# A change to a kernel

A Trainium2 kernel in raw Bass. Each change is traced through the code before it is run; then its result is given, and at the end why.

## The inputs

From the reference program:

~~~python
D_MODEL = 1024
BATCH = 1
SEQ = 256
DEPTH = 2
N_HEADS = 16
HEAD_DIM = D_MODEL // N_HEADS
N_KV_GROUPS = 4
HEADS_PER_GROUP = N_HEADS // N_KV_GROUPS
N_BRANCH = 3
CMP_LEN = 32
CMP_STRIDE = 16
CMP_HIDDEN = 4 * HEAD_DIM
SLC_LEN = 64
SLC_TOP_N = 16
WINDOW = 512
Q_BLOCK = 64
D_FF = 2816
CONV_WIDTH = 3
RMS_EPS = 1e-6
NEG_INF = -1e30
FORCE_SCORE = 1e30
CHUNK = 64
D_RWKV = D_MODEL // 2
RWKV_HEAD = 64
RWKV_HEADS = D_RWKV // RWKV_HEAD
LORA_W = 64
LORA_A = 64
LORA_V = 32
LORA_G = 160
RWKV_GN_EPS = 64e-5
D_MLSTM = D_MODEL // 2
MLSTM_HEADS = 4
MLSTM_HEAD = D_MLSTM // MLSTM_HEADS
CONV_W = 4
MLSTM_NORM_EPS = 1e-5
D_FF_2 = ((8 * D_MODEL // 3 + 255) // 256) * 256
NORM_EPS = 1e-6
HALF = 0.5
RW_SPLITS = (D_RWKV, D_RWKV, D_RWKV, LORA_W, LORA_A, LORA_G)
ML_SPLITS = (D_MLSTM, D_MLSTM, D_MLSTM, D_MLSTM, MLSTM_HEADS, MLSTM_HEADS)
N_RW_IN = 3 * D_RWKV + LORA_W + LORA_A + LORA_G
N_ML_IN = 4 * D_MLSTM + 2 * MLSTM_HEADS
N_GATE = 2 * D_MODEL
def setup_inputs(seed=0):
    out = dict(first_inputs(seed))
    for name, value in second_inputs(seed + 1).items():
        if name != "x":
            out[name + "_2"] = value
    return out
def setup_inputs(seed=0):
    import zlib
    import numpy as np
    out = dict(_drawn_inputs(seed))
    spreads = {}
    factors = {'kv_ada_b': 7.822,
     'rw_w_up_2': 3.368,
     'rw_a0_2': 4.443,
     'rw_k_k_2': 2.786,
     'rw_gn_w_2': 4.45,
     'rw_gn_b_2': 8.0,
     'vres_bias_2': 64.0,
     'ml_conv_b_2': 8.0,
     'ml_i_bias_2': 64.0,
     'ml_norm_w_2': 4.163,
     'ffn2_norm_2': 2.909,
     'vres_down_2': 8.0,
     'vres_up_2': 8.0}
    for name, (base, spread) in spreads.items():
        noise = np.random.default_rng([zlib.crc32(name.encode()), seed]).standard_normal(out[name].shape)
        drawn = base * np.exp(spread * noise) if base else spread * noise
        out[name] = jnp.asarray(drawn.astype(out[name].dtype))
    for name, factor in factors.items():
        out[name] = (out[name] * factor).astype(out[name].dtype)
    return out
~~~

## The kernel

This version passes the check below. Parts that the changes do not touch are left out, as marked.

~~~python
from contextlib import ExitStack
import numpy as np
import concourse.bass as bass
from concourse import mybir
P = 128
TOK = 256
D = 1024
KC = D // P
TILE_COLS = 256
TILE = KC * TILE_COLS
RING = 3
SLOTS = 3
HALF = TILE // 2
# ... lines 14 to 17 left out
NH, NG, DH = 16, 4, 64
N_CMP, CMP_LEN, CMP_STRIDE = 15, 32, 16
MOD_COLS = 72 + 72 + 16
ADA_TILES = MOD_COLS * P // TILE_COLS
# ... lines 22 to 55 left out
    "half": dict(update=4), "ffn": dict(tile=FFN_TILES, half=2 * FFN_TILES, front=HALVES, ffn=1, sums=1),
    "conv": dict(tile=12, half=24, front=12), "lin4": dict(tile=4, half=8, pre=1, sums=1),
    "kv": dict(tile=10, half=20, front=10), "nsa": dict(tile=5, half=10, front=5),
# ... lines 59 to 63 left out
    def __init__(self, kind, at, mod=None, gain=None, source=None, rhs=None, layer=None, riders=()):
        self.kind, self.mod, self.gain, self.source, self.rhs, self.layer = kind, mod, gain, source, rhs, layer
        self.riders = list(riders)
        self.tile, self.half, self.front = at["tile"], at["half"], at["front"]
        self.norm, self.pre, self.turn, self.sums = at["norm"], at["pre"], at["turn"], at["sums"]
        self.post, self.update, self.ffn, self.branch = at["post"], at["update"], at["ffn"], at["branch"]
        self.scaled = at["scaled"]
# ... lines 71 to 74 left out
RIDER_AT = []
# ... lines 76 to 78 left out
def make_plan():
# ... lines 80 to 86 left out
        st, weights = plan[-1], USES[kind].get("tile", 0)
        st.tiles, n = [], at["tile"]
# ... lines 89 to 98 left out
        st.ada = len(RIDER_AT)
# ... lines 100 to 116 left out
    for layer in range(2):
        add("norm", mod=None, gain=f"ffn1{layer}")
        add("ffn")
        add("half")
        add("norm", mod=None, gain=f"mix{layer}")
# ... lines 122 to 124 left out
        add("lin4", rhs="u")
        add("resid")
        add("norm", mod=None, gain=f"ffn2{layer}")
        add("ffn")
        add("half")
    add("final", mod=None, gain="final")
    return plan, at
PLAN, TOTAL = make_plan()
# ... lines 133 to 138 stand in the diff
    return 2.0 ** (-8.0 * (head + 1) / NH)
def split_halves():
    out, run = [], 0
    for st in PLAN:
        n = USES[st.kind].get("half", 0)
        out += [(st.tiles[i // 2], i % 2, run) for i in range(n)]
    return out
SPLIT = split_halves()
class Steps:
    def __init__(self, sem, names):
        self.sem, self.names, self.made = sem, names, 0
        self.value = {n: i + 1 for i, n in enumerate(names)}
    def step(self, name):
        assert self.names[self.made] == name, (name, self.names[self.made])
        self.made += 1
        return self.sem, 1
    def at(self, name):
        return self.sem, self.value[name]
# ... lines 157 to 215 left out
def rwkv_steps(l):
# ... lines 217 to 230 left out
    for lv in range(1, LEVELS):
        first, last = extra_pe.get(lv, ([], []))
        pe += [f"U{lv}_{T}" for T in halves] + first + [f"D{lv}_{T}" for T in halves]
        pe += [f"Tr{lv}_{T}" for T in halves] * (lv < LEVELS - 1) + last
        first, last = extra_act.get(lv, ([], []))
# ... lines 236 to 252 left out
def build(nc, consts_d, vecs_d, c_d, x_d, last_d, cmp_d, lora_d, weights_d, row_d, out_d):
    with ExitStack() as ctx:
        def sb(name, cols, dtype=F32):
            return ctx.enter_context(nc.sbuf_tensor(name, [P, cols], dtype))
        def sem(name):
            return ctx.enter_context(nc.semaphore(name))
        consts, vecs = sb("const_sb", NCONST), sb("vec_sb", NVEC)
        ring = [sb(f"ring{i}", TILE) for i in range(RING)]
# ... lines 261 to 267 stand in the diff
        work = sb("work", 23296)
        bank = [ctx.enter_context(nc.psum_tensor(f"bank{i}", [P, 512], F32)) for i in range(8)]
        FRONT, SPARE = (4, 5), 6
        cond = v_first
        def K(name):
            a, n = CONST[name]
            return consts[:, a:a + n]
        def V(name, i=0, n=1):
            a = VEC[name][0] + i
            return vecs[:, a:a + n]
        def tiles(t, n=KC, w=TOK):
            return t[:, :].rearrange("p (j t) -> p j t", j=n) if w is None else \
                t[:, 0:n * w].rearrange("p (j t) -> p j t", j=n)
        hi3, lo3, y3, sq3 = tiles(h_hi), tiles(h_lo), tiles(y), tiles(sq)
        rings = [r[:, :].rearrange("p (h k c) -> p h k c", h=2, k=KC) for r in ring]
        whi3, wlo3 = ([r[:, :].rearrange("p (k c) -> p k c", k=KC) for r in w] for w in (w_hi, w_lo))
        def carve(start, *dims):
            n = int(np.prod(dims))
            assert start + n <= 23296, (start, n)
            v = work[:, start:start + n]
            if len(dims) == 2:
                v = v.rearrange("p (a b) -> p a b", a=dims[0])
            if len(dims) == 3:
                v = v.rearrange("p (a b c) -> p a b c", a=dims[0], b=dims[1])
            if len(dims) == 4:
                v = v.rearrange("p (a b c d) -> p a b c d", a=dims[0], b=dims[1], c=dims[2])
            return v
        def half(b, i):
            return bank[b][:, i * TOK:(i + 1) * TOK]
        def pair(b):
            return bank[b][:, :].rearrange("p (a t) -> p a t", a=2)
        def quad(b):
# ... lines 300 to 307 stand in the diff
        c_landed = sem("c_landed")
        tile_landed = [sem(f"tile_landed{i}") for i in range(RING)]
        halves_left = sem("halves_left")
# ... lines 311 to 318 stand in the diff
        post_cols, row_saved, row_landed = sem("post_cols"), sem("row_saved"), sem("row_landed")
        cond_ready, mods_taken = sem("cond_ready"), sem("mods_taken")
        gains_ready, u_ready = sem("gains_ready"), sem("u_ready")
        row_scaled, lora_landed = sem("row_scaled"), sem("lora_landed")
        out_ready, out_stored = sem("out_ready"), sem("out_stored")
        cmp_landed = sem("cmp_landed")
        def steps(name):
            return Steps(sem(name), STEPS.get(name, []))
        conv_vec, conv_pool = steps("conv_vector"), steps("conv_pool")
        kv_pe, kv_vec, kv_act, kv_pool = (steps(f"kv_{e}") for e in ("tensor", "vector", "scalar", "pool"))
# ... lines 329 to 334 stand in the diff
        kz = carve(0, 2, NG, 2, TOK)
        vz = carve(4096, 16, 2, P)
        blocks = carve(8192, 2, 16, NG * N_CMP)
        hid = carve(10112, 2, 2, NG * N_CMP)
        w1 = carve(11496, 2, 16, 256)
        w2, hid_tok = carve(20264, 384), carve(20776, 512)
        kcz = carve(10352, NG, 2, N_CMP)
        vcz = carve(10472, NG, 2, P)
# ... lines 343 to 376 left out
        S = act_t[:, 0:256].rearrange("p (j v) -> p j v", j=4)
        small, mu_rest = sb("small", 64), sb("mu_rest", 16)
        ss, ms, rs, root_of = small[:, 48:52], small[:, 52:54], small[:, 54:56], small[:, 56:57]
# ... lines 380 to 385 left out
        def _(sp):
            sp.dma_start(cond[:, :], c_d).then_inc(c_landed, 16)
            for n in range(RING):
                sp.dma_start(ring[n][:, :], weights_d[n]).then_inc(tile_landed[n], 16)
# ... lines 390 to 392 left out
            with sp.Fori(1, N_TILES // RING) as turn:
                for n in range(RING):
                    sp.wait_ge(halves_left, turn * (2 * RING) + 2 * (n + 1 - RING))
                    sp.dma_start(ring[n][:, :], weights_d[bass.ds(turn * RING + n, 1)].rearrange("a p c -> p (a c)")
                                 ).then_inc(tile_landed[n], 16)
            for m in range(N_TILES // RING * RING, N_TILES):
                sp.wait_ge(halves_left, 2 * (m + 1 - RING))
                sp.dma_start(ring[m % RING][:, :], weights_d[m]).then_inc(tile_landed[m % RING], 16)
# ... lines 401 to 406 left out
        def _(pe):
            def tile_wait(n, turn=0):
                pe.wait_ge(tile_landed[n % RING], (turn + (n // RING + 1)) * 16)
            def front_wait(f, extra=0):
                if isinstance(extra, int) and f + extra < 2:
                    return
                pe.wait_ge(front_taken, extra + (f - 1))
            def mm(out, lhsT, rhs, start, stop, skip=False):
                return nc.tensor.matmul(out, lhsT, rhs, start=start, stop=stop, skip_group_check=skip)
            def mm3(out, w_hi_, w_lo_, a_hi, a_lo, start, stop, skip=False):
                mm(out, w_hi_, a_hi, start, False, skip)
                mm(out, w_hi_, a_lo, False, False, skip)
                return mm(out, w_lo_, a_hi, False, stop, skip)
            def half_wait(q, extra=0):
                n, c, _ = SPLIT[q]
                pe.wait_ge(halves_left, extra + (2 * n + c + 1))
            def keep_clock(b, n):
                for _ in range(n):
                    mm(bank[b][:, 0:P], K("ones"), K("ident"), True, True)
            def turn(st):
                if st.turn == 0:
                    pe.wait_ge(consts_landed, 16)
                if st.mod == (1, 1):
# ... lines 430 to 447 stand in the diff
                    ins = mm3(bank[b][:, :], a_hi[:, t], a_lo[:, t], w_hi[w][:, c], w_lo[w][:, c], start, stop)
# ... lines 449 to 466 stand in the diff
                    w = (q + i) % SLOTS
                    for k in range(KC):
                        ins = mm3(half(FRONT[f % 2], i), whi3[w][:, k, :], wlo3[w][:, k, :], hi3[:, k, :], lo3[:, k, :],
                                  k == 0, k == KC - 1)
                    ins.then_inc(half_used, 1)
            def down(st, q, hh, turn=0):
                half_wait(q, turn * 6)
                pe.wait_ge(hidden_ready, turn * 2 + (HALVES * st.ffn + hh + 1))
                a = slice(hh % 2 * TOK, (hh % 2 + 1) * TOK)
                spread(q % SLOTS, act_hi[:, a], act_lo[:, a], hh == 0, hh == HALVES - 1).then_inc(half_used, 1)
            def ffn(st):
                q = st.half
                gate_up(st, q, 0, first=True)
# ... lines 480 to 488 left out
                    pattern(0)
                    with pe.Fori(0, FFN_STEPS - 2) as turn:
                        pattern(1, turn)
                gate_up(st, q + 6 * FFN_STEPS - 4, HALVES - 1)
                down(st, q + 6 * FFN_STEPS - 2, HALVES - 2)
                down(st, q + 6 * FFN_STEPS - 1, HALVES - 1)
            def linear(st, n_tiles, wait=None, first=0):
# ... lines 496 to 508 stand in the diff
            def token_major(st, n_tiles, cols, first):
                for t in range(first, first + n_tiles):
                    f = st.front + t
                    front_wait(f)
                    for i in range(-(-cols // P)):
                        q = st.half + 2 * t + i
                        half_wait(q)
                        w, n = q % SLOTS, min(cols, P)
                        for c in range(2):
                            ts = slice(c * P, (c + 1) * P)
                            for k in range(KC):
                                if cols < P and c == 1 and k == KC - 1:
                                    half_wait(q + 1)
                                ins = mm3(half(FRONT[f % 2], c)[:, i * P:i * P + n], hi3[:, k, ts], lo3[:, k, ts],
                                          whi3[w][:, k, 0:n], wlo3[w][:, k, 0:n], k == 0, k == KC - 1)
                        ins.then_inc(half_used, 1 if cols > P else 2)
            def out_linear(st):
                for k in range(KC):
                    q = st.half + k
                    half_wait(q)
                    pe.wait_ge(h_ready, 8 * st.pre + k + 1)
                    spread(q % SLOTS, hi3[:, k, :], lo3[:, k, :], k == 0, k == KC - 1).then_inc(half_used, 1)
            def wait_h(st):
                return lambda k: pe.wait_ge(h_ready, 8 * st.pre - 8 + k + 1)
            def kv(st):
# ... lines 534 to 558 left out
            def nsa(st):
# ... lines 560 to 579 left out
                def turn(u):
# ... lines 581 to 588 left out
                    ins.then_inc(*at_pe.step(f"turned{u}"))
# ... lines 590 to 614 left out
                        ins = nc.tensor.transpose(quad(2 + i % 2)[0:N_CMP, m, :], pc[:, qt, 4 * q4 + m, :], K("ident"))
# ... lines 616 to 622 left out
            def lin_half(st, t, c, wait=None, last=False, ks=range(KC)):
                f, q = st.front + t, st.half + 2 * t + c
                if c == 0 and 0 in ks:
                    front_wait(f)
                half_wait(q)
                w = q % SLOTS
                for k in ks:
                    if wait:
                        wait(k)
                    if last and k == KC - 1:
                        half_wait(q + 1)
                    ins = mm3(half(FRONT[f % 2], c), whi3[w][:, k, :], wlo3[w][:, k, :], hi3[:, k, :], lo3[:, k, :],
                              k == 0, k == KC - 1)
                if KC - 1 in ks:
                    ins.then_inc(half_used, 2 if last else 1)
            def tok_half(st, t, i):
                f, q = st.front + t, st.half + 2 * t + i
                if i == 0:
                    front_wait(f)
                half_wait(q)
# ... lines 643 to 648 left out
                ins.then_inc(half_used, 1)
            def branch_half(st, t, i):
                f, q = st.front + t + i, st.half + 2 * t + i
                front_wait(f)
                half_wait(q)
# ... lines 654 to 658 left out
                ins.then_inc(half_used, 1)
            def mix(st):
# ... lines 661 to 664 left out
                        ins = nc.tensor.transpose(bank[7][:, c * P:(c + 1) * P], rows[:, 0, c * P:(c + 1) * P], K("ident"))
# ... lines 666 to 687 left out
                def m_sums(p):
                    b = 2 if p == 0 else 0
                    pe.wait_ge(*(M.act.at("em_copy") if p == 0 else M.vec.at("gap7")))
                    if p == 0:
                        pe.wait_ge(front_taken, st.front + 7)
# ... lines 693 to 711 left out
                def low(slot, rhs, name):
                    for j in range(4):
                        ins = mm(half(6 + j // 2, j % 2), lora[:, slot, j * P:(j + 1) * P], rhs, True, True)
                    return ins.then_inc(*R.pe.step(name))
# ... lines 716 to 723 left out
                def r_g():
                    pe.wait_ge(*R.act.at("a"))
                    pe.wait_ge(*R.vec.at("lora_tail"))
                    for j in range(4):
                        mm(half(6 + j // 2, j % 2), lora[:, 2, j * P:(j + 1) * P], lora_in[:, 1, :], True, False)
                        ins = mm(half(6 + j // 2, j % 2), lora[:, 3, j * P:(j + 1) * P], lora_in[:, 2, :], False, True)
                    ins.then_inc(*R.pe.step("g"))
                def r_vg():
                    pe.wait_ge(*R.act.at("g_taken1"))
                    low(3, lora_in[:, 3, :], "vg")
                def r_kk():
                    pe.wait_ge(*R.act.at("kk_sq"))
                    pe.wait_ge(*M.vec.at("centred1"))
                    for j in range(4):
                        ins = mm(half(j // 2, j % 2), K("blk"), e2[:, j, :], True, True)
                    ins.then_inc(*R.pe.step("kk_norm"))
                def r_rk():
                    pe.wait_ge(*M.act.at("var_ln1"))
                    pe.wait_ge(*R.vec.at("rk3"))
# ... lines 743 to 750 stand in the diff
                lin_half(st, 2, 1)
                m_rows()
                lin_half(st, 3, 0)
                m_em()
                lin_half(st, 3, 1)
                lin_half(st, 4, 0)
                lin_half(st, 4, 1)
                tok_half(st, 5, 0)
# ... lines 759 to 762 left out
                lin_half(st, 7, 0)
# ... lines 764 to 813 left out
                def turned_tokens(i, T, b):
# ... lines 815 to 818 left out
                    ins.then_inc(*R.pe.step(f"turned{i}_{T}"))
# ... lines 820 to 845 left out
                pe.wait_ge(front_taken, st.front + 24)
# ... lines 847 to 964 left out
        def _(act):
            def fn(out, in_, f, bias=0.0, scale=1.0, **kw):
                return nc.scalar.activation(out, in_, f, bias=bias, scale=scale, **kw)
            at_half = [0, 0]
            def hi(q, turn=0):
                n, c, _ = SPLIT[q]
                act.wait_ge(tile_landed[n % RING], turn * 16 + (n // RING + 1) * 16)
                if not (isinstance(turn, int) and q < SLOTS):
                    act.wait_ge(half_used, turn * 6 + (q + 1 - SLOTS))
                fn(w_hi[q % SLOTS][:, :], ring[n % RING][:, c * HALF:(c + 1) * HALF], ACT.Copy).then_inc(hi_ready, 1)
            def advance(to):
                while at_half[0] <= to and at_half[0] < N_HALVES and SPLIT[at_half[0]][2] == at_half[1]:
                    hi(at_half[0])
                    at_half[0] += 1
            def open_run():
# ... lines 980 to 985 stand in the diff
                if p >= 2:
                    act.wait_ge(squares_ready, 4 * st.norm + p - 1)
                fn(piece(sq, 2 + p % 2), src, ACT.Square, accum_out=ss[:, p:p + 1]).then_inc(squares_ready, 1)
            def root(st, t):
                act.wait_ge(inv_ready, 2 * st.norm + t + 1)
                fn(rs[:, t:t + 1], ms[:, t:t + 1], ACT.Sqrt, scale=float(D)).then_inc(root_ready, 1)
            def x_wait(st):
                def wait(p):
                    if st.x_from is None:
                        act.wait_ge(x_landed, 16)
                    else:
                        act.wait_ge(x_ready, st.update - 4 + p + 1)
                return wait
            def norm(st):
                open_run()
                if st.norm:
                    advance(st.half + 1)
                ready = x_wait(st)
                for p in range(4):
                    ready(p)
# ... lines 1006 to 1028 stand in the diff
                            continue
                    ins.then_inc(h_hi_ready, 1)
            def final(st):
                ready = x_wait(st)
                for p in range(4):
                    ready(p)
                    square(st, p, piece(x, p))
# ... lines 1036 to 1041 stand in the diff
                    if p == 2:
                        root(st, 0)
                root(st, 1)
            def parts(st, src, wait):
                for j in range(KC):
                    wait(j)
                    fn(hi3[:, j, :], src(j), ACT.Copy).then_inc(h_hi_ready, 1)
            def ffn(st):
                q = st.half
                def gate(hh, j, turn=0):
                    f = st.front + hh
                    act.wait_ge(half_used, turn * 6 + (q + j + 1))
                    if not (isinstance(turn, int) and f < 2):
                        act.wait_ge(front_taken, turn * 2 + (f - 1))
# ... lines 1056 to 1078 left out
            def nsa(st):
                advance(st.half + 3)
                act.wait_ge(*kv_pe.at("hidden"))
                fn(hid_tok[0:NG * N_CMP, :], bank[7][0:NG * N_CMP, :], ACT.Gelu_apprx_tanh).then_inc(*kv_act.step("gelu"))
                advance(st.half + 9)
                act.wait_ge(half_used, st.half + 10)
                act.wait_ge(front_taken, st.front + 4)
                fn(gate_tok[:, :, :], pair(FRONT[(st.front + 4) % 2])[:, :, 0:3 * NH], ACT.Sigmoid
                   ).then_inc(front_taken, 1)
# ... lines 1088 to 1090 left out
                def exps(u):
                    nk = (u // 2 % 2 + 1) * P
                    act.wait_ge(*at_vec.at(f"max{u}"))
                    for br in range(2):
                        nc.scalar.activation(s_buf[u % 3][:, br, 0:nk], s_buf[u % 3][:, br, 0:nk], ACT.Exp,
                                             bias=at_small[:, 2 * (u % 2) + br:2 * (u % 2) + br + 1], scale=1.0,
                                             accum_out=at_small[:, 8 + 2 * (u % 2) + br:8 + 2 * (u % 2) + br + 1]
                                             ).then_inc(*at_act.step(f"exp{u}_{br}"))
                def copy(u):
                    qt = u // 2 % 2
                    act.wait_ge(*at_pe.at(f"turned{u}"))
# ... lines 1102 to 1105 left out
                    fn(o, a, ACT.Copy).then_inc(*at_act.step(f"pt{u}"))
# ... lines 1107 to 1111 left out
            def mix(st):
# ... lines 1113 to 1116 left out
                def scaled(t, out, scale, bias=None):
                    f = st.front + t
                    act.wait_ge(half_used, st.half + 2 * t + 2)
                    for c, o in enumerate(out):
                        ins = fn(o, half(FRONT[f % 2], c), ACT.Identity, scale=scale[c], bias=bias[c] if bias else 0.0)
                    ins.then_inc(row_scaled, 1)
# ... lines 1123 to 1128 left out
                def silu(p):
                    act.wait_ge(front_taken, st.front + p + 2)
                    fn(qk[:, 2 * p:2 * p + 2, :], qk[:, 2 * p:2 * p + 2, :], ACT.Silu).then_inc(*M.act.step(f"silu{p}"))
                def take(t, out, f, step=None):
                    n = st.front + t
                    act.wait_ge(half_used, st.half + 2 * t + 2)
                    act.wait_ge(front_taken, n)
                    ins = fn(out, pair(FRONT[n % 2]), f)
                    ins.then_inc(front_taken, 1)
# ... lines 1138 to 1150 left out
                fn(rt[:, 2, :], rt[:, 2, :], ACT.Ln, bias=1.0).then_inc(*M.act.step("ln_f"))
# ... lines 1152 to 1156 left out
                fn(rows[64:68, 2, :], rt[:, 4, :], ACT.Exp, scale=-1.0).then_inc(*M.act.step("em_row"))
# ... lines 1158 to 1181 left out
                act.wait_ge(front_taken, st.front + 8)
                fn(small[:, 0:1], m_o[:, 1, 0:1], ACT.Copy).then_inc(*M.act.step("sig_o0"))
                go(20)
                take(8, m_o[:, 2:4, :], ACT.Sigmoid)
                act.wait_ge(front_taken, st.front + 9)
                fn(small[:, 0:1], m_o[:, 3, 0:1], ACT.Copy).then_inc(*M.act.step("sig_o1"))
# ... lines 1188 to 1191 left out
                act.wait_ge(front_taken, st.front + 10)
# ... lines 1193 to 1256 left out
                fn(e8[:, :, :], e5[:, :, :], ACT.Exp, scale=-EXP_MINUS_HALF).then_inc(*R.act.step("E"))
# ... lines 1258 to 1260 left out
                fn(y_hi[:, :, :], y_b[:, :, :], ACT.Copy).then_inc(*M.act.step("yb_hi"))
# ... lines 1262 to 1268 left out
                def tokens(i, T, b):
                    act.wait_ge(*R.pe.at(f"turned{i}_{T}"))
                    fn(flat(tok[i], T), bank[b][:, :], ACT.Copy).then_inc(*R.act.step(f"tok{i}_{T}"))
                def flat(t, T):
                    return t[:, 2 * T:2 * T + 2].rearrange("p c j t -> p (c j t)")
                def a_v(T):
                    act.wait_ge(*R.pe.at(f"AV_{T}"))
                    fn(flat(av, T), bank[4 + T][:, :], ACT.Copy).then_inc(*R.act.step(f"AV_{T}"))
                for i in range(4):
                    tokens(i, 0, 4 + i)
                for T in range(2):
                    act.wait_ge(*R.pe.at(f"X0t_{T}"))
                    fn(flat(X, T), bank[1 + 2 * T][:, :], ACT.Copy).then_inc(*R.act.step(f"X0_{T}"))
                for lv in range(1, LEVELS - 1):
# ... lines 1283 to 1287 left out
                    for T in range(2):
                        act.wait_ge(*R.pe.at(f"Tr{lv}_{T}"))
                        fn(flat(X_t, T), bank[1 + 2 * T][:, :], ACT.Copy).then_inc(*R.act.step(f"Xt{lv}_{T}"))
# ... lines 1291 to 1295 left out
                for T in range(2):
                    act.wait_ge(*R.pe.at(f"W_{T}"))
                    fn(flat(wneg, T), bank[4 + T][:, :], ACT.Copy, scale=-1.0).then_inc(*R.act.step(f"W_{T}"))
                    act.wait_ge(*R.pe.at(f"XK_{T}"))
                    fn(flat(xkt, T), bank[2 * T][:, :], ACT.Copy).then_inc(*R.act.step(f"XK_{T}"))
            def gates(st, R):
                def take(t):
                    f = st.front + t
                    act.wait_ge(half_used, st.half + 2 * t + 2)
                    fn(sgate[:, 2 * t:2 * t + 2, :], pair(FRONT[f % 2]), ACT.Sigmoid).then_inc(front_taken, 1)
# ... lines 1306 to 1324 left out
                fn(y_hi[:, :, :], y_a[:, :, :], ACT.Copy).then_inc(*R.act.step("ya_hi"))
# ... lines 1326 to 1332 left out
            for st in PLAN:
# ... lines 1334 to 1343 left out
                elif st.kind == "lin4":
                    if st.rhs == "conv_y":
                        act.wait_ge(half_used, st.half)
# ... lines 1347 to 1349 left out
                    else:
                        act.wait_ge(half_used, st.half - 4)
                        for j in range(KC):
                            act.wait_ge(u_ready, 4 * st.branch - 4 + j // 2 + 1)
                            fn(hi3[:, j, :], u[:, j, :], ACT.Copy).then_inc(h_hi_ready, 1)
# ... lines 1355 to 1369 left out
        def _(pool):
# ... lines 1371 to 1381 left out
            for st in PLAN:
# ... lines 1383 to 1392 left out
                elif st.kind == "lin4" and st.rhs == "conv_y":
                    pool.wait_ge(half_used, st.half)
# ... lines 1395 to 1399 left out
                elif st.kind == "mix":
# ... lines 1401 to 1404 left out
                    pool.wait_ge(h_ready, 8 * st.pre)
                    nc.gpsimd.memset(S[:, :, :], 0.0).then_inc(*R.pool.step("S0"))
        @block.vector
        def _(dve):
            tt, ts_, stt = nc.vector.tensor_tensor, nc.vector.tensor_scalar, nc.vector.scalar_tensor_tensor
            cp = nc.vector.tensor_copy
            at_half = [0, SPLIT[0][2]]
            GROUPS = [0, 0, 0]
            def lo(q, turn=0):
                n, c, _ = SPLIT[q]
# ... lines 1415 to 1420 stand in the diff
                    n, c, _ = SPLIT[at_half[0]]
                    while c and n + 1 in RIDER_OF:
                        n += 1
                        modulate(n)
                    at_half[0] += 1
            def modulate(n):
                a = RIDER_OF[n]
                w = ring[n % RING][:, :].rearrange("p (g k) -> p g k", g=2)
                dve.wait_ge(tile_landed[n % RING], (n // RING + 1) * 16)
                if a:
                    dve.wait_ge(halves_left, 2 * (RIDER_AT[a - 1] + 1))
                for g in range(2):
                    col = ADA_COL[a] + g
# ... lines 1434 to 1436 left out
                ins.then_inc(halves_left, 2)
                if a % 4 == 3:
                    finish_group(ADA_COL[a - 3], n)
            def finish_group(c0, n):
                dve.wait_ge(halves_left, 2 * (n + 1))
# ... lines 1442 to 1444 left out
                tt(m, m, V("mod_b", c0, 8), ALU.add).then_inc(mods_taken, 1)
                GROUPS[0] += 1
                dve.wait_ge(mods_taken, GROUPS[0])
                q, what = (6, (c0 - 144) // 8) if c0 >= 144 else (c0 // 24, c0 // 8 % 3)
                if what == 1:
                    g = V("kv_norm", 0, 8) if q == 6 else V("norm_g", 16 * q, 8)
                    stt(out=pre_gain[:, 8 * q:8 * q + 8], in0=m, scalar=1.0, in1=g, op0=ALU.add, op1=ALU.mult
                        ).then_inc(gains_ready, 1)
                    GROUPS[1] += 1
                    dve.wait_ge(gains_ready, GROUPS[1])
                if what == 2:
                    stt(out=post_gain[:, 8 * q:8 * q + 8], in0=m, scalar=1.0 if q % 3 == 1 else 0.5,
                        in1=V("norm_g", 16 * q + 8, 8), op0=ALU.mult, op1=ALU.mult).then_inc(post_cols, 1)
            def ada(st):
                dve.wait_ge(cond_ready, 1)
                for n in RIDER_AT[:st.ada]:
                    modulate(n)
# ... lines 1462 to 1467 stand in the diff
            def inverse(st, t):
                dve.wait_ge(squares_ready, 4 * st.norm + 2 * t + 2)
                ts_(ms[:, t:t + 1], ss[:, 2 * t:2 * t + 1], ss[:, 2 * t + 1:2 * t + 2], D * RMS_EPS, ALU.add, ALU.add
# ... lines 1471 to 1504 stand in the diff
                    bank_wait(st, p)
                    tt(piece(y, p), bank[p][:, :], piece(row, p % 2), ALU.mult).then_inc(z_ready, 1)
                    if p == 2:
                        inverse(st, 0)
                for p in range(4):
                    dve.wait_ge(z_ready, 4 * st.post + p + 1)
                    dve.wait_ge(root_ready, 2 * st.norm + p // 2 + 1)
                    stt(out=piece(x, p), in0=piece(y, p), scalar=rs[:, p // 2:p // 2 + 1], in1=piece(x, p),
                        op0=ALU.mult, op1=ALU.add).then_inc(x_ready, 1)
                    if p == 0:
                        inverse(st, 1)
            def final(st):
                for t in range(2):
                    inverse(st, t)
                dve.wait_ge(row_landed, 16 * 7)
                for p in range(4):
                    dve.wait_ge(root_ready, 2 * st.norm + p // 2 + 1)
                    stt(out=piece(y, p), in0=piece(x, p), scalar=rs[:, p // 2:p // 2 + 1], in1=piece(row, p % 2),
                        op0=ALU.mult, op1=ALU.mult).then_inc(out_ready, 1)
            def parts(st, src, first=0, last=KC):
                for j in range(first, last):
                    dve.wait_ge(h_hi_ready, 8 * st.pre + j + 1)
                    tt(lo3[:, j, :], src(j), hi3[:, j, :].bitcast(F32), ALU.subtract).then_inc(h_ready, 1)
            def take(st, t, out, n=2):
                f = st.front + t
                advance(st.half + 2 * t + 3)
                dve.wait_ge(half_used, st.half + 2 * t + 2)
                cp(out, pair(FRONT[f % 2])[:, 0:n, :]).then_inc(front_taken, 1)
            def ffn(st):
                q = st.half
                def gated(hh, turn=0, slot_free=None):
# ... lines 1536 to 1538 left out
                    tt(act_t[:, a], silu_t[:, (f % 2) * TOK:(f % 2 + 1) * TOK], half(FRONT[f % 2], 1), ALU.mult
                       ).then_inc(front_taken, 1)
                    if slot_free is not None:
                        dve.wait_ge(half_used, turn * 6 + slot_free)
                    dve.wait_ge(front_taken, turn * 2 + (f + 1))
                    cp(act_hi[:, a], act_t[:, a]).then_inc(hidden_hi, 1)
                    dve.wait_ge(hidden_hi, turn * 2 + (h + 1))
                    tt(act_lo[:, a], act_t[:, a], act_hi[:, a].bitcast(F32), ALU.subtract).then_inc(hidden_ready, 1)
# ... lines 1547 to 1568 left out
            def bank_wait(st, p):
                if p < 3:
                    dve.wait_ge(y_sums, 3 * st.sums - 3 + p + 1)
                else:
                    dve.wait_ge(half_used, st.half)
# ... lines 1574 to 1578 left out
            def resid(st):
                for p in range(4):
                    bank_wait(st, p)
                    tt(piece(x, p), bank[p][:, :], piece(x, p), ALU.add).then_inc(x_ready, 1)
# ... lines 1583 to 1600 left out
            def conv(st):
                dve.wait_ge(*conv_pool.at("pad"))
                for t in range(12):
                    p, g = t // 3, t % 3
                    take(st, t, conv_z[:, 8 * g + 2 * p:8 * g + 2 * p + 2, :])
                    if g == 2 and p < 3:
                        dve.wait_ge(front_taken, st.front + t + 1)
                        conv_rows(p)
            def kv(st):
                for t in range(4):
                    f, s = st.front + t, t // 2
                    advance(st.half + 2 * t + 3)
                    dve.wait_ge(half_used, st.half + 2 * t + 2)
# ... lines 1614 to 1624 left out
                    ins.then_inc(front_taken, 1)
                dve.wait_ge(front_taken, st.front + 4)
                cp(small[:, 0:1], V("pos")).then_inc(*kv_vec.step("blocks"))
                dve.wait_ge(*kv_pool.at("zero"))
                for t in range(4):
                    f, br = st.front + 4 + t, t // 2
                    advance(st.half + 2 * (4 + t) + 3)
                    dve.wait_ge(half_used, st.half + 2 * (4 + t) + 2)
# ... lines 1633 to 1636 left out
                    ins.then_inc(front_taken, 1)
                for br in range(2):
                    f = st.front + 8 + br
                    advance(st.half + 2 * (8 + br) + 3)
                    dve.wait_ge(half_used, st.half + 2 * (8 + br) + 2)
# ... lines 1642 to 1646 left out
                    ins.then_inc(front_taken, 1)
            def again(st):
                advance(st.half + 1)
                dve.wait_ge(half_used, st.half)
# ... lines 1651 to 1662 left out
            def nsa(st):
# ... lines 1664 to 1709 left out
                def first(u):
# ... lines 1711 to 2115 left out
def constant_array():
# ... lines 2117 to 2127 left out
    for lv in range(LEVELS):
        b = 1 << lv
        first, second = (s, u) if lv == 0 else (u, s)
# ... lines 2131 to 2169 left out
def weight_tiles(a):
# ... lines 2171 to 2208 left out
    kv = a["kv_w"].reshape(D, 3, 2, NG * DH)
# ... lines 2210 to 2271 left out
~~~

## The check

Each version is built for the chip and then run in the instruction-level simulator with its race detector on. The run must end, and the outputs must be finite and agree with the reference within bounds. A version can fail by a data race, a semaphore race, a deadlock, NaN or inf, wrong values, a read of memory that it has not written, or a refusal by the build. The simulator fills memory that was never written with NaN and refuses most reads of bytes that still belong to an earlier tile.

## Change 1, to the kernel above

~~~diff
--- before.py
+++ after.py
@@ -133,6 +133,7 @@
 N_TILES = TOTAL["tile"]
 N_HALVES = TOTAL["half"]
 ADA_COL = [2 * i for i in range(36)] + [144 + 2 * i for i in range(8)] + [72 + 2 * i for i in range(36)]
+GROUPS_MADE = [ADA_COL[4 * i] for i in range(ADA_TILES // 4)]
 RIDER_OF = {n: a for a, n in enumerate(RIDER_AT)}
 assert len(RIDER_AT) == ADA_TILES
 def slope(head):
@@ -261,7 +262,7 @@
         w_hi, w_lo = ([sb(f"w_{e}{i}", HALF, F32R) for i in range(SLOTS)] for e in ("hi", "lo"))
         h_hi, h_lo = sb("h_hi", KC * TOK, F32R), sb("h_lo", KC * TOK, F32R)
         x, y, sq = sb("x", KC * TOK), sb("y", KC * TOK), sb("sq", KC * TOK)
-        act_t, silu_t, diag = sb("act_t", 2 * TOK), sb("silu_t", 2 * TOK), sb("diag", 2 * P)
+        act_t, silu_t = sb("act_t", 2 * TOK), sb("silu_t", 2 * TOK)
         act_hi, act_lo = sb("act_hi", 2 * TOK, F32R), sb("act_lo", 2 * TOK, F32R)
         mods, pre_gain, post_gain = sb("mods", MOD_COLS), sb("pre_gain", 56), sb("post_gain", 48)
         v_first = sb("v_first", 4 * TOK)
@@ -300,8 +301,14 @@
             return bank[b][:, :].rearrange("p (a t) -> p a t", a=4)
         def piece(t, p):
             return t[:, p * 512:(p + 1) * 512]
-        def chunk(j):
-            return bank[j % 4][:, j // 4 * TOK:(j // 4 + 1) * TOK]
+        def chunk(st, j):
+            if j < 4:
+                return half(j, 0)
+            return half(6 if j < 6 else FRONT[(st.front + 1) % 2] if st.mod == (1, 1) else 7, j % 2)
+        def whole(st):
+            return (4, 5, 6, 7) if st.mod is None else (0, 2, 4, 5)
+        def chunk_turned(st, j):
+            return 8 * st.turn + (j + 1 if j < 4 else 6 if j < 6 else 8)
         def mod_col(layer, sub, what):
             return 72 * layer + 24 * sub + 8 * what
         consts_landed, vecs_landed, x_landed = sem("consts_landed"), sem("vecs_landed"), sem("x_landed")
@@ -311,8 +318,10 @@
         hi_ready, half_used = sem("hi_ready"), sem("half_used")
         front_taken, silu_ready = sem("front_taken"), sem("silu_ready")
         hidden_hi, hidden_ready = sem("hidden_hi"), sem("hidden_ready")
+        h_full = sem("h_full")
+        x_scaled = [sem(f"x_scaled{t}") for t in range(2)]
         squares_ready, meansq_ready, inv_ready = sem("squares_ready"), sem("meansq_ready"), sem("inv_ready")
-        root_ready, diag_ready, turned = sem("root_ready"), sem("diag_ready"), sem("turned")
+        root_ready, turned = sem("root_ready"), sem("turned")
         z_ready = sem("z_ready")
         h_scaled, h_hi_ready, h_ready = sem("h_scaled"), sem("h_hi_ready"), sem("h_ready")
         y_sums, x_ready = sem("y_sums"), sem("x_ready")
@@ -329,6 +338,7 @@
         at_pe, at_vec, at_act, at_pool = (steps(f"attention_{e}") for e in ("tensor", "vector", "scalar", "pool"))
         ML = [Engines(steps, f"mlstm{l}") for l in range(2)]
         RW = [Engines(steps, f"rwkv{l}") for l in range(2)]
+        xs = carve(23296 - 2048, 4, 512)
         conv_z = carve(0, 24, TOK)
         conv_v = carve(6144, 8, ZW)
         conv_y = carve(6144 + 8 * ZW, 8, TOK)
@@ -430,18 +440,15 @@
                     compress()
                 else:
                     keep_clock(SPARE, KEEP_BEFORE.get(st.x_from, 0))
-                for j, t in ([(j, 0) for j in range(4)] + [(j, 1) for j in range(4)]
-                             + [(j, t) for j in range(4, KC) for t in range(2)]):
-                    if j == 0:
-                        pe.wait_ge(diag_ready, 2 * st.turn + t + 1)
-                    if j >= 4 and t == 0 and st.mod is None:
-                        pe.wait_ge(h_ready, 8 * st.pre + j - 3)
-                    elif j >= 4 and t == 0:
-                        pe.wait_ge(h_scaled, 8 * st.scaled + j - 3)
-                    ins = mm(chunk(j)[:, t * P:(t + 1) * P], x[:, t * D + j * P:t * D + (j + 1) * P],
-                             diag[:, t * P:(t + 1) * P], True, True)
-                    if t == 1:
-                        ins.then_inc(turned, 1)
+                pe.wait_ge(front_taken, st.front) if st.front else None
+                for o in range(2):
+                    for t in range(2):
+                        pe.wait_ge(x_scaled[t], 2 * st.turn + o + 1)
+                        for j in range(4 * o, 4 * o + 4):
+                            ins = nc.tensor.transpose(chunk(st, j)[:, t * P:(t + 1) * P],
+                                                      xs[:, 2 * t + o, j % 4 * P:(j % 4 + 1) * P], K("ident"))
+                            if t == 1:
+                                ins.then_inc(turned, 1)
             def spread(w, a_hi, a_lo, start, stop):
                 for b in range(4):
                     t, c = slice(b // 2 * P, (b // 2 + 1) * P), slice(b % 2 * 512, (b % 2 + 1) * 512)
@@ -449,18 +456,20 @@
                     if stop and b < 3:
                         ins.then_inc(y_sums, 1)
                 return ins
+            def first_tile(q, f, wait):
+                half_wait(q + 1)
+                for k in range(KC):
+                    wait(k)
+                    for i in range(2):
+                        w = (q + i) % SLOTS
+                        ins = mm3(half(FRONT[f % 2], i), whi3[w][:, k, :], wlo3[w][:, k, :], hi3[:, k, :],
+                                  lo3[:, k, :], k == 0 and i == 0, k == KC - 1, True)
+                ins.then_inc(half_used, 2)
             def gate_up(st, q, hh, turn=0, first=False):
                 f = st.front + hh
                 front_wait(f, turn * 2)
                 if first:
-                    half_wait(q + 1)
-                    for k in range(KC):
-                        pe.wait_ge(h_ready, 8 * st.pre - 8 + k + 1)
-                        for i in range(2):
-                            w = (q + i) % SLOTS
-                            ins = mm3(half(FRONT[f % 2], i), whi3[w][:, k, :], wlo3[w][:, k, :], hi3[:, k, :],
-                                      lo3[:, k, :], k == 0 and i == 0, k == KC - 1, True)
-                    ins.then_inc(half_used, 2)
+                    first_tile(q, f, wait_h(st))
                     return
                 for i in range(2):
                     half_wait(q + i, turn * 6)
@@ -496,13 +505,14 @@
                 for t in range(first, first + n_tiles):
                     f = st.front + t
                     front_wait(f)
+                    if t == first and wait:
+                        first_tile(st.half + 2 * t, f, wait)
+                        continue
                     for c in range(2):
                         q = st.half + 2 * t + c
                         half_wait(q)
                         w = q % SLOTS
                         for k in range(KC):
-                            if t == first and c == 0 and wait:
-                                wait(k)
                             ins = mm3(half(FRONT[f % 2], c), whi3[w][:, k, :], wlo3[w][:, k, :], hi3[:, k, :],
                                       lo3[:, k, :], k == 0, k == KC - 1)
                         ins.then_inc(half_used, 1)
@@ -743,8 +753,8 @@
                     for j in range(4):
                         ins = mm(half(2 + j // 2, j % 2), K("blk"), e8[:, j, :], True, True)
                     ins.then_inc(*R.pe.step("rk_sum"))
-                lin_half(st, 0, 0, wait_h(st))
-                lin_half(st, 0, 1)
+                front_wait(st.front)
+                first_tile(st.half, st.front, wait_h(st))
                 lin_half(st, 1, 0)
                 lin_half(st, 1, 1)
                 lin_half(st, 2, 0)
@@ -980,6 +990,9 @@
                 if at_half[0] < N_HALVES and SPLIT[at_half[0]][2] != at_half[1]:
                     act.wait_ge(halves_left, 2 * SPLIT[at_half[0]][0])
                     at_half[1] = SPLIT[at_half[0]][2]
+            def gain_count(c):
+                return sum((g - 144) // 8 == 1 if g >= 144 else g // 8 % 3 == 1
+                           for g in GROUPS_MADE[:GROUPS_MADE.index(c) + 1])
             def root_table():
                 fn(root_of, K("ones")[:, 0:1], ACT.Sqrt)
             def square(st, p, src):
@@ -1006,23 +1019,38 @@
                     square(st, p, piece(x, p))
                 for t in range(2):
                     root(st, t)
-                    act.wait_ge(root_ready, 2 * st.norm + t + 1)
-                    fn(diag[:, t * P:(t + 1) * P], K("ident"), ACT.Identity, scale=rs[:, t:t + 1]
-                       ).then_inc(diag_ready, 1)
+                    if t == 0:
+                        act.wait_ge(root_ready, 2 * st.norm + 1)
+                    fn(xs[:, t, :], piece(x, t), ACT.Identity, scale=rs[:, 0:1]).then_inc(x_scaled[0], 1)
                 parts_of_h(st)
             def again(st):
                 advance(st.half + 1)
                 act.wait_ge(half_used, st.half)
                 parts_of_h(st)
             def parts_of_h(st):
+                if st.mod is not None:
+                    q = 6 if st.mod == "kv" else 3 * st.mod[0] + st.mod[1]
+                    sh = mod_col(*st.mod, 0) if st.mod != "kv" else 144
+                    act.wait_ge(mods_taken, GROUPS_MADE.index(sh) + 1)
+                    act.wait_ge(gains_ready, gain_count(sh + 8))
                 for j in range(KC):
+                    if st.kind == "norm":
+                        act.wait_ge(turned, chunk_turned(st, j))
+                    full = whole(st)
                     if st.mod is None:
-                        act.wait_ge(turned, 8 * st.turn + j + 1)
-                        ins = fn(hi3[:, j, :], chunk(j), ACT.Identity, scale=V(st.gain, j))
+                        scale, bias = V(st.gain, j), 0.0
                     else:
-                        shift = mod_col(*st.mod, 0) if st.mod != "kv" else 144
-                        act.wait_ge(h_scaled, 8 * st.scaled + j + 1)
-                        ins = fn(hi3[:, j, :], y3[:, j, :], ACT.Identity, bias=mods[:, shift + j:shift + j + 1])
+                        scale, bias = pre_gain[:, 8 * q + j:8 * q + j + 1], mods[:, sh + j:sh + j + 1]
+                    if j in full:
+                        fn(y3[:, j, :], chunk(st, j), ACT.Identity, scale=scale, bias=bias).then_inc(h_full, 1)
+                        act.wait_ge(h_full, 4 * st.scaled + full.index(j) + 1)
+                        ins = fn(hi3[:, j, :], y3[:, j, :], ACT.Copy)
+                    elif st.mod is None:
+                        ins = fn(hi3[:, j, :], chunk(st, j), ACT.Identity, scale=scale)
+                    else:
+                        act.wait_ge(h_scaled, 4 * st.scaled + (1, 3, 6, 7).index(j) + 1)
+                        ins = fn(hi3[:, j, :], y3[:, j, :], ACT.Identity, bias=bias)
+                    if st.mod is not None:
                         if j == (5 if st.pre else 1):
                             ins.then_inc(h_hi_ready, 1)
                             advance(st.half + (2 if st.pre else 1))
@@ -1036,6 +1064,7 @@
                 for t in range(2):
                     root(st, t)
             def post(st):
+                advance(st.half + 1)
                 for p in range(4):
                     act.wait_ge(z_ready, 4 * st.post + p + 1)
                     square(st, p, bank[p][:, :])
@@ -1415,6 +1444,16 @@
                 dve.wait_ge(hi_ready, turn * 6 + (q + 1))
                 tt(w_lo[q % SLOTS][:, :], ring[n % RING][:, c * HALF:(c + 1) * HALF], w_hi[q % SLOTS][:, :].bitcast(F32),
                    ALU.subtract).then_inc(halves_left, 1)
+            def lo_part(q, i):
+                n, c, _ = SPLIT[q]
+                if i == 0:
+                    dve.wait_ge(hi_ready, q + 1)
+                o = slice(i * HALF // 2, (i + 1) * HALF // 2)
+                r = slice(c * HALF + i * HALF // 2, c * HALF + (i + 1) * HALF // 2)
+                ins = tt(w_lo[q % SLOTS][:, o], ring[n % RING][:, r], w_hi[q % SLOTS][:, o].bitcast(F32), ALU.subtract)
+                if i:
+                    ins.then_inc(halves_left, 1)
+                    at_half[0] += 1
             def advance(to):
                 while at_half[0] <= to and at_half[0] < N_HALVES and SPLIT[at_half[0]][2] == at_half[1]:
                     lo(at_half[0])
@@ -1462,6 +1501,8 @@
                     if n == RIDER_AT[st.ada - 3]:
                         for t in range(2):
                             inverse(PLAN[1], t)
+                    if n == RIDER_AT[st.ada - 2]:
+                        second_scaled(PLAN[1])
             def open_run():
                 if at_half[0] < N_HALVES:
                     at_half[1] = SPLIT[at_half[0]][2]
@@ -1471,34 +1512,57 @@
                     ).then_inc(meansq_ready, 1)
                 dve.wait_ge(meansq_ready, 2 * st.norm + t + 1)
                 nc.vector.reciprocal(ms[:, t:t + 1], ms[:, t:t + 1]).then_inc(inv_ready, 1)
+            def second_scaled(st):
+                dve.wait_ge(root_ready, 2 * st.norm + 2)
+                for o in range(2):
+                    ts_(xs[:, 2 + o, :], piece(x, 2 + o), rs[:, 1:2], None, ALU.mult).then_inc(x_scaled[1], 1)
             def norm(st):
                 if st.norm:
-                    for t in range(2):
-                        inverse(st, t)
                     open_run()
-                    advance(st.half + 1)
+                    advance(st.half)
+                    inverse(st, 0)
+                    lo_part(st.half + 1, 0)
+                    inverse(st, 1)
+                    second_scaled(st)
+                    lo_part(st.half + 1, 1)
                 if st.mod is None:
                     for j in range(KC):
                         dve.wait_ge(h_hi_ready, 8 * st.pre + j + 1)
-                        stt(out=lo3[:, j, :], in0=chunk(j), scalar=V(st.gain, j), in1=hi3[:, j, :].bitcast(F32),
-                            op0=ALU.mult, op1=ALU.subtract).then_inc(h_ready, 1)
+                        if j in whole(st):
+                            ins = tt(lo3[:, j, :], y3[:, j, :], hi3[:, j, :].bitcast(F32), ALU.subtract)
+                        else:
+                            ins = stt(out=lo3[:, j, :], in0=chunk(st, j), scalar=V(st.gain, j),
+                                      in1=hi3[:, j, :].bitcast(F32), op0=ALU.mult, op1=ALU.subtract)
+                        ins.then_inc(h_ready, 1)
                     return
                 scaled_parts(st)
             def scaled_parts(st):
                 q = 6 if st.mod == "kv" else 3 * st.mod[0] + st.mod[1]
                 sh = mod_col(*st.mod, 0) if st.mod != "kv" else 144
-                for j in range(KC + 2):
-                    if j == 3 and st.pre == 0:
-                        advance(st.half + 1)
-                    if j < KC:
-                        if st.kind == "norm":
-                            dve.wait_ge(turned, 8 * st.turn + j + 1)
-                        ts_(y3[:, j, :], chunk(j), pre_gain[:, 8 * q + j:8 * q + j + 1], None, ALU.mult
-                            ).then_inc(h_scaled, 1)
-                    if j >= 2:
-                        dve.wait_ge(h_hi_ready, 8 * st.pre + j - 1)
-                        stt(out=lo3[:, j - 2, :], in0=y3[:, j - 2, :], scalar=mods[:, sh + j - 2:sh + j - 1],
-                            in1=hi3[:, j - 2, :].bitcast(F32), op0=ALU.add, op1=ALU.subtract).then_inc(h_ready, 1)
+                def scaled(j):
+                    if st.kind == "norm":
+                        dve.wait_ge(turned, chunk_turned(st, j))
+                    ts_(y3[:, j, :], chunk(st, j), pre_gain[:, 8 * q + j:8 * q + j + 1], None, ALU.mult).then_inc(h_scaled, 1)
+                def low(j):
+                    dve.wait_ge(h_hi_ready, 8 * st.pre + j + 1)
+                    if j in whole(st):
+                        ins = tt(lo3[:, j, :], y3[:, j, :], hi3[:, j, :].bitcast(F32), ALU.subtract)
+                    else:
+                        ins = stt(out=lo3[:, j, :], in0=y3[:, j, :], scalar=mods[:, sh + j:sh + j + 1],
+                                  in1=hi3[:, j, :].bitcast(F32), op0=ALU.add, op1=ALU.subtract)
+                    ins.then_inc(h_ready, 1)
+                scaled(1)
+                low(0)
+                scaled(3)
+                if st.pre == 0:
+                    advance(st.half + 1)
+                for j in (1, 2, 3):
+                    low(j)
+                scaled(6)
+                low(4)
+                scaled(7)
+                for j in (5, 6, 7):
+                    low(j)
             def post(st):
                 dve.wait_ge(row_landed, 16 * (st.post + 1))
                 for p in range(4):
~~~

### Trace

1. The diff, hunk by hunk.
   - Plan: `GROUPS_MADE` lists the modulation groups in production order.
   - Buffers: `diag` goes; `xs = carve(23296 - 2048, 4, 512)` takes work columns 21248 to 23295.
   - Banks: `chunk(st, j)` puts chunks 0 to 3 in the low halves of banks 0 to 3, chunks 4 and 5 in bank 6, and 6 and 7 in bank 7, or in a front bank for mod (1, 1).
   - Semaphores: `h_full` and two `x_scaled` arrive; `diag_ready` goes.
   - PE: diagonal matmuls become transposes of `xs`; `first_tile` serves gate_up, linear and mix.
   - ACT: scales half of `xs`, makes four whole chunks, takes `advance` in `post`.
   - DVE: `lo_part`, `second_scaled`, and a new order in `norm` and `scaled_parts`.

2. `xs` contents. ACT runs `fn(xs[:, t, :], piece(x, t), ..., scale=rs[:, 0:1])` for t = 0, 1. Is piece 1 token tile 0? The old read was `x[:, t * D + j * P:...]` with D = 1024 and pieces of 512, so pieces 0 and 1 are tile 0 and take rs column 0. DVE writes `xs[:, 2 + o, :]` from pieces 2 and 3 with rs column 1. PE reads `xs[:, 2 * t + o, j % 4 * P...]`: chunk 5, t = 1 reads row 3, columns 128 to 255, which is x column 1024 + 640. Indices agree.

3. `x_scaled` counts. Each norm gives each semaphore two increments, by one engine. PE waits 2*turn + 1 then 2*turn + 2. `rs[:, 0:1]` is read after `act.wait_ge(root_ready, 2 * st.norm + 1)`, and column 1 after `dve.wait_ge(root_ready, 2 * st.norm + 2)`. Both are real waits.

4. `turned`. Only t = 1 increments, in the order j = 0..3, then 4..7. Chunk 2 needs 3, chunks 4 and 5 need 6, chunks 6 and 7 need 8, matching `chunk_turned`. At 6 both tiles of chunks 4 and 5 are in bank 6, so PE has left it. Bank 7 is read only at 8. The PSUM rule of the Trainium skill, that two engines on one bank and quadrant collide even at different columns, is met.

5. ACT against DVE on banks. Modulated: ACT reads chunks 0, 2, 4, 5 (banks 0, 2, 6); DVE reads 1, 3, 6, 7 (banks 1, 3 and 7 or a front). Disjoint. Unmodulated: ACT alone reads 4 to 7; for j below 4 DVE reads bank j after `h_hi_ready` j + 1, while ACT has moved to another bank. Disjoint.

6. Mod (1, 1). The hidden result of `compress()` stays in bank 7 until Gelu in `nsa`, hence the front bank. PE waits `front_taken` ≥ st.front before writing it. `first_tile` uses FRONT[st.front % 2], the other bank; the tile after it reuses the chunk bank only after h_ready for all eight k, which follows `scaled(7)`. Closed.

7. `again` rereads the chunks of an earlier norm, now also in banks 6 and 7. Printed `keep_clock` on bank 6 is inside `turn`. The omitted PE kv lines decide whether anything else there touches 6 or 7; nothing printed does.

8. `xs` against other work tenants. `hid_tok` spans 20776 to 21287, so it shares 40 columns. It is written by ACT in `nsa`, after ACT's own `turned` waits for that norm, so the transposes have read `xs`. The next norm writes `xs` after x_ready of a later update, behind the attention. `w1` ends at 19688 and `w2` at 20648. Other carves are omitted.

9. `h_full` and `h_scaled`. Four increments each per modulated stage, waits at 4*st.scaled + index. For unmodulated norms `h_full` still rises by 4; is st.scaled then still counting? `USES` is keyed by kind and unmodulated norms have kind "norm" too, so the printed pattern advances it with every norm; the exact entry is omitted. `h_scaled` is not waited on there. Whole chunks are read by ACT after the `h_full` wait, and by DVE after `h_hi_ready`.

10. DVE and ACT order. DVE: scaled 1, low 0, scaled 3, low 1, 2, 3, scaled 6, low 4, scaled 7, low 5 to 7. ACT at j = 1 needs count 1; j = 3 needs 2; j = 6 needs 3, given after low 3; j = 7 needs 4, given after low 4. In the first norm ACT's advance at j = 1 supplies the hi that DVE's advance waits for. No cycle.

11. Gains now read by ACT. `gain_count(sh + 8)` counts groups with what == 1 up to that group, and `mods_taken` waits for index + 1. For (1, 0), sh = 72 sits at index 11 after 144 and 152. DVE formerly read the same columns in its own order, so they exist before this stage. Closed.

12. `lo_part`. It needs `at_half[0]` = st.half + 1; `advance(st.half)` before it gives that, unless an earlier advance ran further. Printed `take` reaches half + 2t + 3, which passes the end of its stage by two, but the printed stage using it, conv, leads into lin4 rather than directly into a norm; omitted lin4 lines cannot be settled. The second part's increment covers the first on in-order DVE (strict FIFO in the Trainium skill).

13. `lo_part` also lacks `while c and n + 1 in RIDER_OF`. Would a rider after the first tile of a norm's consumer be lost? If so its `halves_left` += 2 never comes and later waits hang. Where riders stand is in the omitted plan lines, so no such rider is shown. This remains the main doubt.

14. `first_tile` starts only at k = 0, i = 0. By the Trainium skill, that first_mm clears the bits of the whole bank, so the i = 1 half overwrites at its first matmul and accumulates afterwards. Right. It gives `half_used` 2, as the two old halves did, and needs both lo halves, which DVE makes before the low parts it waits for.

15. ACT `post` advance. hi(st.half + 1) waits half_used ≥ st.half - 1, which PE reaches without `post`. Its tile needs only earlier DVE work. No cycle.

16. `second_scaled(PLAN[1])` in ada follows both inverses at the rider before; ACT's roots need only these. Operands are F32 for the transposes, and DVE reads SBUF only. SBUF shrinks by `diag`.

17. Weighing: no fault follows from printed lines. The riskiest new access is the front bank for chunks 6 and 7, closed by `pe.wait_ge(front_taken, st.front)` and the h_ready waits. The forecast is a pass; a deadlock from a rider skipped by `lo_part` is the leading alternative.

Verdict before the run: it passes the check (chance of passing: 66 in 100).

### Result

The version passed the check. It also gave the right result on a Trainium2 chip.

## Why change 1 passed

A near version failed with a data race:

~~~text
PsumBankConflict: PSUM bank conflict (core 0): DVE READ(bank3) and the earlier Activation READ(bank3) both use PSUM bank 3, partitions 0-31, and nothing orders them: the earlier instruction is Activation instruction #18 and engine DVE is only synchronized with Activation instructions through #17.
Prior Instruction I-15781 : ACT Activation wait:S[turned]>=4 out=[dt.float32r@h_hi_set+768:[[2048, 128], [1, 256]]] in=[dt.float32@bank3_set:[[512, 128], [1, 256]], dt.float32@mods_set+3:[[160, 128], [1, 1]], dt.float32@pre_gain_set+3:[[56, 128], [1, 1]], 0] func=ActivationFunctionType.Identity  update:S[h_hi_ready]++1
[cut]
~~~

From that version to this one:

~~~diff
--- before.py
+++ after.py
@@ -306,4 +306,6 @@
                 return half(j, 0)
             return half(6 if j < 6 else FRONT[(st.front + 1) % 2] if st.mod == (1, 1) else 7, j % 2)
+        def whole(st):
+            return (4, 5, 6, 7) if st.mod is None else (0, 2, 4, 5)
         def chunk_turned(st, j):
             return 8 * st.turn + (j + 1 if j < 4 else 6 if j < 6 else 8)
@@ -1035,14 +1037,19 @@
                     if st.kind == "norm":
                         act.wait_ge(turned, chunk_turned(st, j))
+                    full = whole(st)
                     if st.mod is None:
-                        ins = fn(hi3[:, j, :], chunk(st, j), ACT.Identity, scale=V(st.gain, j))
+                        scale, bias = V(st.gain, j), 0.0
                     else:
                         scale, bias = pre_gain[:, 8 * q + j:8 * q + j + 1], mods[:, sh + j:sh + j + 1]
-                        if j % 2:
-                            ins = fn(hi3[:, j, :], chunk(st, j), ACT.Identity, scale=scale, bias=bias)
-                        else:
-                            fn(y3[:, j, :], chunk(st, j), ACT.Identity, scale=scale, bias=bias).then_inc(h_full, 1)
-                            act.wait_ge(h_full, 4 * st.scaled + j // 2 + 1)
-                            ins = fn(hi3[:, j, :], y3[:, j, :], ACT.Copy)
+                    if j in full:
+                        fn(y3[:, j, :], chunk(st, j), ACT.Identity, scale=scale, bias=bias).then_inc(h_full, 1)
+                        act.wait_ge(h_full, 4 * st.scaled + full.index(j) + 1)
+                        ins = fn(hi3[:, j, :], y3[:, j, :], ACT.Copy)
+                    elif st.mod is None:
+                        ins = fn(hi3[:, j, :], chunk(st, j), ACT.Identity, scale=scale)
+                    else:
+                        act.wait_ge(h_scaled, 4 * st.scaled + (1, 3, 6, 7).index(j) + 1)
+                        ins = fn(hi3[:, j, :], y3[:, j, :], ACT.Identity, bias=bias)
+                    if st.mod is not None:
                         if j == (5 if st.pre else 1):
                             ins.then_inc(h_hi_ready, 1)
@@ -1522,6 +1529,10 @@
                     for j in range(KC):
                         dve.wait_ge(h_hi_ready, 8 * st.pre + j + 1)
-                        stt(out=lo3[:, j, :], in0=chunk(st, j), scalar=V(st.gain, j), in1=hi3[:, j, :].bitcast(F32),
-                            op0=ALU.mult, op1=ALU.subtract).then_inc(h_ready, 1)
+                        if j in whole(st):
+                            ins = tt(lo3[:, j, :], y3[:, j, :], hi3[:, j, :].bitcast(F32), ALU.subtract)
+                        else:
+                            ins = stt(out=lo3[:, j, :], in0=chunk(st, j), scalar=V(st.gain, j),
+                                      in1=hi3[:, j, :].bitcast(F32), op0=ALU.mult, op1=ALU.subtract)
+                        ins.then_inc(h_ready, 1)
                     return
                 scaled_parts(st)
@@ -1529,19 +1540,28 @@
                 q = 6 if st.mod == "kv" else 3 * st.mod[0] + st.mod[1]
                 sh = mod_col(*st.mod, 0) if st.mod != "kv" else 144
-                for j in range(KC):
-                    if j == 1 and st.pre == 0:
-                        advance(st.half + 1)
-                    if j % 2:
-                        if st.kind == "norm":
-                            dve.wait_ge(turned, chunk_turned(st, j))
-                        ts_(y3[:, j, :], chunk(st, j), pre_gain[:, 8 * q + j:8 * q + j + 1], None, ALU.mult
-                            ).then_inc(h_scaled, 1)
+                def scaled(j):
+                    if st.kind == "norm":
+                        dve.wait_ge(turned, chunk_turned(st, j))
+                    ts_(y3[:, j, :], chunk(st, j), pre_gain[:, 8 * q + j:8 * q + j + 1], None, ALU.mult).then_inc(h_scaled, 1)
+                def low(j):
                     dve.wait_ge(h_hi_ready, 8 * st.pre + j + 1)
-                    if j % 2:
-                        dve.wait_ge(h_scaled, 4 * st.scaled + j // 2 + 1)
-                        stt(out=lo3[:, j, :], in0=y3[:, j, :], scalar=mods[:, sh + j:sh + j + 1],
-                            in1=hi3[:, j, :].bitcast(F32), op0=ALU.add, op1=ALU.subtract).then_inc(h_ready, 1)
+                    if j in whole(st):
+                        ins = tt(lo3[:, j, :], y3[:, j, :], hi3[:, j, :].bitcast(F32), ALU.subtract)
                     else:
-                        tt(lo3[:, j, :], y3[:, j, :], hi3[:, j, :].bitcast(F32), ALU.subtract).then_inc(h_ready, 1)
+                        ins = stt(out=lo3[:, j, :], in0=y3[:, j, :], scalar=mods[:, sh + j:sh + j + 1],
+                                  in1=hi3[:, j, :].bitcast(F32), op0=ALU.add, op1=ALU.subtract)
+                    ins.then_inc(h_ready, 1)
+                scaled(1)
+                low(0)
+                scaled(3)
+                if st.pre == 0:
+                    advance(st.half + 1)
+                for j in (1, 2, 3):
+                    low(j)
+                scaled(6)
+                low(4)
+                scaled(7)
+                for j in (5, 6, 7):
+                    low(j)
             def post(st):
                 dve.wait_ge(row_landed, 16 * (st.post + 1))
~~~

The likeliest break is two engines reading one PSUM bank with nothing between them. The rule is the PSUM page's: ScalarE and VectorE on one bank and quadrant collide, reads against reads included. The message applies the same rule.

In the near version, ACT read every chunk itself. For odd `j` DVE also ran `ts_(y3[:, j, :], chunk(st, j), ...)` after waiting for `turned`, with `h_hi_ready` known only through the previous chunk. The prior instruction is ACT's read of bank 3 with `mods_set+3`, that is chunk 3. DVE was synchronized through #17 and the read was #18. The DVE instruction is cut; it is likely that `ts_` for `j` = 3.

Now `whole(st)` gives each bank one reader in modulated stages. ACT takes chunks 0, 2, 4, 5 (banks 0, 2, 6). DVE takes 1, 3, 6, 7 (banks 1, 3 and bank 7 or a front bank). For DVE's chunks ACT waits on `h_scaled` and reads only `y3`.

Without modulation, `(4, 5, 6, 7)` belong to ACT alone. DVE reads chunks 0 to 3 after `dve.wait_ge(h_hi_ready, 8 * st.pre + j + 1)`. The near form let DVE read chunk 4 while ACT could read chunk 5 in the same bank 6; that pair was not run to a message.

The trace in hindsight. The forecast was right. Step 5 decided it: one reader per bank where modulated, an `h_hi_ready` wait otherwise.

Step 14 is false for the first norm in "which DVE makes before the low parts it waits for". With `st.pre == 0`, `low(0)` precedes `advance(st.half + 1)`. It does no harm: PE waits for both halves before any `h_ready`.

Steps 7, 8, 9, 12 and 13 rested partly on left-out lines: other uses of banks 6 and 7, other carves, the `st.scaled` entry, earlier advances and rider positions. The pass settles them for this plan: no rider was lost through `lo_part`, and `at_half` stood where it had to.

To carry over. When PSUM reads are divided between ScalarE and VectorE, list the bank of each chunk and confirm that each bank has one reader or a semaphore wait between its two readers. Chunks that share a bank must be assigned together, unless a wait orders their two readers.
